# A change to a kernel

A Trainium2 kernel in raw Bass. Each change is traced through the code before it is run; then its result is given, and at the end why.

## The inputs

From the reference program:

~~~python
D_MODEL = 1024
BATCH = 1
SEQ = 512
DEPTH = 1
DEC_BATCH = 1
DEC_SEQ = 512
PAST_LEN = 128
HEAD_DIM = 64
MIX_WIDTH = D_MODEL
A_WIDTH = MIX_WIDTH // 2
B_WIDTH = MIX_WIDTH - A_WIDTH
A_HEADS = A_WIDTH // HEAD_DIM
A_KV_HEADS = A_HEADS // 4
A_GROUP = A_HEADS // A_KV_HEADS
B_HEADS = B_WIDTH // HEAD_DIM
Q_BLOCK = 128
GRID_W = 64
WIN_ROWS = 8
WIN_COLS = 16
ROPE_THETA = 10000.0
ROPE_AXIS_DIM = HEAD_DIM // 2
D_FF = 4 * D_MODEL
EPS = 1e-6
IN_COLS = A_WIDTH + 2 * A_KV_HEADS * HEAD_DIM + 3 * B_WIDTH
kernel_name = "hybrid_gqa_axialrope_natten_encoder"
_drawn_inputs = setup_inputs
def setup_inputs(seed: int = 0) -> dict:
    key = jax.random.key(seed)
    ks = jax.random.split(key, 16)
    f32 = jnp.float32
    def gain(k, shape):
        return (1.0 + 0.02 * jax.random.normal(k, shape)).astype(f32)
    def weight(k, shape, fan_in):
        return (jax.random.normal(k, shape) * fan_in ** -0.5).astype(f32)
    return {
        "x_prompt": jax.random.normal(ks[0], (BATCH, SEQ, D_MODEL), f32),
        "x_sample": jax.random.normal(ks[1], (DEC_BATCH, DEC_SEQ, D_MODEL), f32),
        "norm_attn_g": gain(ks[2], (DEPTH, D_MODEL)),
        "w_in": weight(ks[3], (DEPTH, D_MODEL, IN_COLS), D_MODEL),
        "q_norm_g": gain(ks[4], (DEPTH, HEAD_DIM)),
        "k_norm_g": gain(ks[5], (DEPTH, HEAD_DIM)),
        "nat_rel_bias": (0.1 * jax.random.normal(ks[6], (DEPTH, B_HEADS, 2 * WIN_ROWS - 1, 2 * WIN_COLS - 1))).astype(f32),
        "out_norm_a_g": gain(ks[7], (DEPTH, A_WIDTH)),
        "out_norm_b_g": gain(ks[8], (DEPTH, B_WIDTH)),
        "w_out": weight(ks[9], (DEPTH, MIX_WIDTH, D_MODEL), MIX_WIDTH),
        "norm_mlp_g": gain(ks[10], (DEPTH, D_MODEL)),
        "w_up": weight(ks[11], (DEPTH, D_MODEL, D_FF), D_MODEL),
        "w_down": weight(ks[12], (DEPTH, D_FF, D_MODEL), D_FF),
        "final_norm_g": gain(ks[13], (D_MODEL,)),
    }
def setup_inputs(seed=0):
    import zlib
    import numpy as np
    out = dict(_drawn_inputs(seed))
    spreads = {}
    factors = {'q_norm_g': 5.538,
     'k_norm_g': 4.674,
     'out_norm_a_g': 5.317,
     'out_norm_b_g': 5.513,
     'norm_mlp_g': 3.856,
     'final_norm_g': 2.729}
    for name, (base, spread) in spreads.items():
        noise = np.random.default_rng([zlib.crc32(name.encode()), seed]).standard_normal(out[name].shape)
        drawn = base * np.exp(spread * noise) if base else spread * noise
        out[name] = __import__('jax').numpy.asarray(drawn.astype(out[name].dtype))
    for name, factor in factors.items():
        out[name] = (out[name] * factor).astype(out[name].dtype)
    return out
~~~

## The kernel

This version passes the check below. Parts that the changes do not touch are left out, as marked.

~~~python
from contextlib import ExitStack
import numpy as np
import concourse.bass as bass
from concourse import mybir
F32 = mybir.dt.float32
F32R = mybir.dt.float32r
ALU = mybir.AluOpType
ACT = mybir.ActivationFunctionType
AX_X = mybir.AxisListType.X
P = 128
D = 1024
SEQ = 512
NB = 2
TOK = NB * SEQ
NT = TOK // P
TPB = NT // NB
DT = D // P
HD = 64
AH, KVH, BH = 8, 2, 8
GW, GH = 64, 8
WC = 16
COLS_PER_TILE = P // GH
FF = 4 * D
EPS = 1e-6
QSCALE = HD ** -0.5
# ... lines 26 to 34 left out
BROW, BLEN, BPAD = 2 * WC - 1, 480, 7
NZ = 2 * WC - 1
# ... lines 37 to 40 left out
PC = 512
RAW_SLOTS = 4
W_SLOTS = 4
# ... lines 44 to 52 left out
PAIR_SLOTS = 3
# ... lines 54 to 59 left out
A_BANKS, OB_BANK, PT_BANK, PREP_BANK, OA_BANK, B_BANK = (0, 1, 2), 3, 4, 5, 6, 7
SB_SLOTS, PROB_SLOTS, PTA_SLOTS, PTB_SLOTS = 3, 3, 2 * TPB, 2
BIG = 3.0e38
PREPS = [(None, ("K", 0)), (None, ("Q", 0)), (4, ("Q", 1)), (8, ("Q", 2)), (16, ("Q", 3)), (20, ("K", 1)),
# ... lines 64 to 69 stand in the diff
    return OB_BANK if head == NB * AH - 1 else OA_BANK
def prep_bank(n):
    return PT_BANK if n == 1 else PREP_BANK
def smax_at(s):
# ... lines 74 to 80 left out
def b_at(s, lag=0):
    return s - lag if 0 <= s - lag < NBS else None
A_EVENTS = []
# ... lines 84 to 90 left out
    def __init__(self, what, weight, col0, width, seqs, banks, weave=None, weave_at=1):
        self.what, self.weight, self.col0, self.width = what, weight, col0, width
# ... lines 93 to 143 left out
UP_BANK = {0: 4, 1: 6, 3: 0, 2: 4, 4: 4, 5: 0, 6: 4}
# ... lines 145 to 194 left out
    for axis, pos in enumerate((row, col)):
# ... lines 196 to 210 left out
def encoder_program(nc, xs_in, w_in, bias_tab, w_gains, norm_mlp_gain, final_gain, qk_gains, w_out, w_up, w_down,
                    rope_c, mask_c, ident_c, ys_out):
    with ExitStack() as ctx:
        def sb(name, shape, dt=F32, where=ctx):
            return where.enter_context(nc.sbuf_tensor(name, shape, dt))
        def sem(name):
            return ctx.enter_context(nc.semaphore(name))
        ident = sb("ident", [P, P])
# ... lines 219 to 227 left out
        stat = sb("stat", [P, 4, NT, 2])
        half_ms = sb("half_ms", [P, NT])
        rms = sb("rms", [P, 4, NT, 2])
        rstd = sb("rstd", [P, 4, NT, 2])
        eps = sb("eps", [P, 1])
# ... lines 233 to 275 left out
        out_gain = sb("out_gain", [P, D], F32, space)
# ... lines 277 to 289 left out
        space.close()
        space = ExitStack()
        stg = sb("stg", [P, 4, SEQ], F32R, space)
        space.close()
# ... lines 294 to 300 stand in the diff
        space.close()
        space = ExitStack()
        qkb_1 = sb("qkb_1", [P, 2 * BH * HD // P, SEQ], F32, space)
        qkb_0 = sb("qkb_0", [P, 2 * BH * HD // P, SEQ], F32, space)
        space.close()
        space = ExitStack()
        xr_low = sb("xr_low", [P, TPB, D], F32, space)
        turnA_1 = sb("turnA_1", [P, PTA_SLOTS, SEQ], F32, space)
        space.close()
        xr = sb("xr", [P, NT, D])
# ... lines 311 to 322 left out
        yo = sb("yo", [P, NT, D], F32, space)
# ... lines 324 to 326 left out
        turnA, vsh, qkb = (turnA_0, turnA_1), (vsh_0, vsh_1), (qkb_0, qkb_1)
        k_hh, k_lo1 = (k_hh_0, k_hh_1), (k_lo1_0, k_lo1_1)
        ps = [ctx.enter_context(nc.psum_tensor(f"ps{i}", [P, PC], F32)) for i in range(8)]
        xg_ready = sem("xg_ready")
        half_ready = sem("half_ready")
        prep_turned = sem("prep_turned")
        prep_hi = sem("prep_hi")
        prep_lo = sem("prep_lo")
# ... lines 335 to 340 stand in the diff
        w_landed = [sem(f"w_landed{s}") for s in range(RAW_SLOTS)]
        const_landed = sem("const_landed")
        pool_landed = sem("pool_landed")
        gain_landed = sem("gain_landed")
        mlp_gain_landed = sem("mlp_gain_landed")
        h_summed = sem("h_summed")
        hs_hi = sem("hs_hi")
# ... lines 348 to 363 left out
        act_evac = sem("act_evac")
        dve_evac = sem("dve_evac")
        sumsq = sem("sumsq")
        rms_ready = sem("rms_ready")
        rstd_ready = sem("rstd_ready")
        eps_ready = sem("eps_ready")
        hrms_ready = sem("hrms_ready")
        xn_ready = sem("xn_ready")
# ... lines 372 to 374 left out
        pool_step = sem("pool_step")
# ... lines 376 to 412 left out
        def over(ap, axis, n):
            shape = list(ap.shape)
            return ap.unsqueeze(axis).to_broadcast(shape[:axis] + [n] + shape[axis:])
        def tok_rows(dram, t):
            rows = dram.rearrange("(r c) d -> c r d", r=GH)
            c0 = (t % TPB) * COLS_PER_TILE
            return rows[c0:c0 + COLS_PER_TILE, :, :]
# ... lines 420 to 449 left out
        def wait_weight(eng, c, up, v, kt):
            ph = phase_of(c, up)
            if v in (0, 1, 5):
                eng.wait_ge(b_landed[{0: 0, 1: 2, 5: 3}[v]], 32 * (ph + 1))
            elif v == 6 and not up:
                eng.wait_ge(t4_done, 2 * c + kt + 1)
            else:
                eng.wait_ge(t_done, sum_no(ph, v, kt) + 1)
# ... lines 458 to 468 left out
        def split_waits_raw(eng, n):
            raw = raw_no(n)
            eng.wait_ge(w_landed[raw % RAW_SLOTS], (raw // RAW_SLOTS + 1) * 16)
        def wait_bank(eng, full_before, pos, nbanks, last_piece):
            if pos < nbanks - 1:
                eng.wait_ge(bank_full, full_before + (pos + 1))
            else:
                eng.wait_ge(w_used, last_piece + 1)
# ... lines 477 to 496 left out
        def _(sp):
            def load_x(t, dst, landed):
                sp.dma_start(dst, tok_rows(xs_in[t // TPB], t)).then_inc(landed, 16)
            def load_x_halves(t):
                for h in range(2):
                    cols = slice(h * PC, (h + 1) * PC)
                    sp.dma_start(pj[:, t, cols], tok_rows(xs_in[t // TPB], t)[:, :, cols]).then_inc(x_landed[t], 16)
            def load_piece(n, src, width):
                raw = raw_no(n)
                if raw >= RAW_SLOTS:
                    before = raw - RAW_SLOTS if raw < PIECE_DOWN + RAW_SLOTS else n - RAW_SLOTS
                    sp.wait_ge(lo_split, before + 1)
                dst = w_raw[:, raw % RAW_SLOTS, 0:width]
                if len(src.shape) == 3:
                    dst = dst.rearrange("p (k c) -> p k c", k=2)
                sp.dma_start(dst, src).then_inc(w_landed[raw % RAW_SLOTS], 16)
            def load_pieces(n0, n1):
                for n in range(n0, n1):
                    src, width = w_piece(n)
                    load_piece(n, src, width)
# ... lines 517 to 529 stand in the diff
            sp.dma_start(mask[:, :, :].rearrange("p v z -> p (v z)"), mask_c).then_inc(pool_landed, 16)
            for h in range(BH):
                src = bass.AP(bias_tab.tensor, h * BLEN, [[1, COLS_PER_TILE], [BROW, GH], [1, GH * NZ]])
                sp.dma_start(bias_raw[:, h, :], src).then_inc(pool_landed, 16)
                load_pieces(NT + h, NT + h + 1)
            load_pieces(2 * NT, 3 * NT)
            load_pieces(3 * NT, PIECE_OUT)
            def load_stack(head):
# ... lines 538 to 540 left out
                rows = slice(head % 2 * HD, (head % 2 + 1) * HD)
                landed = stk_landed[head % STK_SLOTS]
                for part, dst in enumerate((slice(0, HD), slice(HD, P))):
                    sp.dma_start(stk_at(head)[dst, 0, :].bitcast(F32), stg[rows, part, :].bitcast(F32)).then_inc(landed, 16)
                    sp.dma_start(stk_at(head)[dst, 1:3, :].bitcast(F32), stg[rows, 2:4, :].bitcast(F32)).then_inc(landed, 16)
            top, bottom = slice(0, HD), slice(HD, P)
# ... lines 547 to 559 left out
            def load_vsh(b, c0, c1, landed):
                t0 = b * TPB
                sp.dma_start(vsh[b][0:64, :, c0:c1], pj[64:P, t0:t0 + 3, TVB + c0:TVB + c1]).then_inc(landed, 16)
                sp.dma_start(vsh[b][64:P, :, c0:c1], pj[0:64, t0 + 1:t0 + 4, TVB + c0:TVB + c1]).then_inc(landed, 16)
# ... lines 564 to 571 left out
            sp.wait_ge(act_evac, ACT0)
            sp.wait_ge(dve_evac, DVE0)
# ... lines 574 to 642 left out
            sp.dma_start(out_gain[:, :], final_gain.to_broadcast([P, D])).then_inc(gain_landed, 16)
            for t, late in STORE_ORDER:
# ... lines 645 to 648 left out
                cols = half_of(t, late)
                sp.dma_start(tok_rows(ys_out[t // TPB], t)[:, :, cols], yo[:, t, cols]).then_inc(y_stored, 16)
            sp.wait_ge(y_stored, 16 * len(STORE_ORDER))
        def norm_no(m, t):
            return m * NT + t - (TPB if m else 0)
        def y_part(t, j):
            if j == 0:
                return pj[:, t, 0:D // 2].rearrange("p (g c) -> p g c", c=2 * HD)
            return pj[:, t, TVB:TMW].rearrange("p (g c) -> p g c", c=A_VW)[:, :, 1:1 + 2 * HD]
        def norm_src(m, t):
            if m == 0:
                return [(pj[:, t, 0:D], 0, D)]
            if m == 1:
                return [(pj[:, t, 0:D // 2].rearrange("p (g c) -> p g c", c=2 * HD), 0, D // 2),
                        (pj[:, t, TVB:TMW].rearrange("p (g c) -> p g c", c=A_VW)[:, :, 1:1 + 2 * HD], D // 2, D)]
            return [(xr[:, t, :], 0, D)]
        def norm_dst(m, t, c0, c1):
            dst = xn[:, t % 2, c0:c1]
            return dst.rearrange("p (g c) -> p g c", c=2 * HD) if m == 1 else dst
        SQ0 = [0, NT, 3 * NT, 4 * NT]
        def norm_src_wait(eng, m, t):
            if m == 0:
                eng.wait_ge(x_landed[t], 32)
            elif m == 1:
                eng.wait_ge(yA_written, AH * (t // TPB + 1))
                eng.wait_ge(yB_written, BH * (t // TPB + 1))
            else:
                eng.wait_ge(dve_evac, DVE0 + NT * (t // TPB) + TPB + t % TPB + 1)
        def act_square(act, m, t):
            norm_src_wait(act, m, t)
# ... lines 679 to 681 left out
            for g, (src, c0, c1) in enumerate(parts):
                nc.scalar.activation(norm_dst(m, t, c0, c1), src, ACT.Square,
                                     accum_out=stat[:, m, t, g:g + 1]).then_inc(sumsq, 1)
            n = len(parts)
# ... lines 686 to 691 stand in the diff
        def hT_part(part, t, j):
            return hT[t // TPB][:, part, 4 * j:4 * j + 4, (t % TPB) * P:(t % TPB + 1) * P]
        def h_hi(k, b, c0, c1):
            return hT[b][:, 0, k, c0:c1]
        def h_lo(k, b, c0, c1):
            return hT[b][:, 1, k, c0:c1]
        def act_hT_hi(act, m, t):
            for j in range(2):
                act.wait_ge(xT_ready, 2 * (m * NT + t) + j + 1)
                nc.scalar.copy(hT_part(0, t, j),
                               norm_bank(m, t, j)[:, :].rearrange("p (d q) -> p d q", q=P)).then_inc(hT_hi_ready, 1)
        def dve_norm(dve, m, t):
            parts = norm_src(m, t)
            e = norm_no(m, t)
            n = len(parts)
            dve.wait_ge(rms_ready, e + 1)
            nc.vector.reciprocal(rstd[:, m, t, 0:n], rms[:, m, t, 0:n]).then_inc(rstd_ready, 1)
            dve.wait_ge(rstd_ready, e + 1)
            if m == 2:
                dve.wait_ge(mlp_gain_landed, 16)
            for g, (src, c0, c1) in enumerate(parts):
                if m == 2:
                    last = nc.vector.scalar_tensor_tensor(norm_dst(m, t, c0, c1), src, rstd[:, m, t, g:g + 1],
                                                          mlp_gain[:, c0:c1], ALU.mult, ALU.mult)
                else:
                    last = nc.vector.tensor_scalar(norm_dst(m, t, c0, c1), src, rstd[:, m, t, g:g + 1], None, ALU.mult)
            last.then_inc(xn_ready, 1)
        def dve_hT_lo(dve, m, t):
            for j in range(2):
                dve.wait_ge(hT_hi_ready, 2 * (m * NT + t) + j + 1)
                nc.vector.tensor_tensor(hT_part(1, t, j),
                                        norm_bank(m, t, j)[:, :].rearrange("p (d q) -> p d q", q=P),
                                        hT_part(0, t, j).bitcast(F32), ALU.subtract).then_inc(hT_lo_ready, 1)
# ... lines 725 to 748 stand in the diff
                first = blk.weave_at
                if first + 1 <= k < first + 1 + TPB:
                    lag(m, b * TPB + k - first - 1)
                for i in range(TPB):
                    if k == (i if i < 2 else first - 1 + i):
                        mine(m, b * TPB + i)
        def piece_gain(n):
            if BLOCKS[n // DT].weight == "w_up":
                return None
            return w_gain[:, {"w_in": 0, "w_out": 1}[BLOCKS[n // DT].weight], n % DT:n % DT + 1]
        def act_split(act, n, slot, width=PC, g=None):
            split_waits_raw(act, n)
            free_slot(act, n)
            if n == 0:
                act.wait_ge(gain_landed, 16)
            src = w_raw[:, raw_no(n) % RAW_SLOTS, 0:width]
            if g is None:
                ins = nc.scalar.copy(w_hi[:, slot, 0:width], src)
            else:
                ins = nc.scalar.mul(w_hi[:, slot, 0:width], src, g)
            ins.then_inc(hi_split, 1)
        def dve_split(dve, n, slot, width=PC, g=None):
            dve.wait_ge(hi_split, n + 1)
            src, hi = w_raw[:, raw_no(n) % RAW_SLOTS, 0:width], w_hi[:, slot, 0:width].bitcast(F32)
            if g is None:
                ins = nc.vector.tensor_tensor(w_lo[:, slot, 0:width], src, hi, ALU.subtract)
            else:
                ins = nc.vector.scalar_tensor_tensor(w_lo[:, slot, 0:width], src, g, hi, ALU.mult, ALU.subtract)
            ins.then_inc(lo_split, 1)
        def evac_dst(blk, t):
            if blk.what == "qa":
                return pj[:, t, TQA:TQA + blk.width].rearrange("p (g c) -> p g c", c=2 * HD)
            if blk.what == "kv":
                return pj[:, t, TKA:TKA + 2 * (2 * HD + 1)].rearrange("p (g c) -> p g c", c=2 * HD + 1)[:, :, 0:2 * HD]
            return pj[:, t, TVB:TMW].rearrange("p (g c) -> p g c", c=A_VW)[:, :, 1:1 + 2 * HD]
        def width_of(n):
            return BLOCKS[n // DT].width if n < PIECE_DOWN else PC
# ... lines 786 to 790 left out
        def wait_vsh(eng, b, h):
            if h == 0:
                eng.wait_ge(vsh_landed[b], 32)
            elif b == 0:
                eng.wait_ge(vsh_rest, 32)
# ... lines 796 to 805 left out
        def _(pe):
# ... lines 807 to 837 left out
            def run_block(i, bank_wait, also=None):
                blk = BLOCKS[i]
                kind = "fm" if blk.what in ("qb", "kb", "up") else "tm"
                paired = blk.what == "up" and blk.weave is None
                for k in range(FIRST_WAVE if i == 0 else 0, DT - 2 if paired else DT):
                    n = i * DT + k
                    pe.wait_ge(lo_split, n + 1)
                    products(n % W_SLOTS, k, DT - 1, kind, (h_hi, h_lo), blk.banks, blk.seqs, bank_wait, blk.width)
                    if blk.weave and blk.weave_at <= k < blk.weave_at + TPB:
                        pe_norm(pe, blk.weave[0], blk.weave[1] * TPB + k - blk.weave_at)
                    if also:
                        also(k)
                if paired:
                    pe.wait_ge(lo_split, (i + 1) * DT)
                    last_two_products(lambda k: (i * DT + k) % W_SLOTS, DT - 1, kind, (h_hi, h_lo), blk.banks,
                                      blk.seqs)
            pe.wait_ge(const_landed, 16)
# ... lines 855 to 857 left out
            def after_norm0(pos, bank):
# ... lines 859 to 878 left out
            pe_norm(pe, 0, TPB)
            def after_tm(evacs):
                def wait(pos, bank):
                    pe.wait_ge(dve_evac if bank % 2 else act_evac, evacs + bank // 2 + 1)
# ... lines 883 to 893 stand in the diff
            def wait_a_bank(ev):
                n = A_EVENT_NO[ev] - len(A_BANKS)
                if n >= 0:
                    what, u = A_EVENTS[n]
                    pe.wait_ge(max_ready if what == "smax" else pA_ready, u + 1)
                else:
                    bank = n + len(A_BANKS)
                    pe.wait_ge(dve_evac if bank % 2 else act_evac, ACT0 - 2 + bank // 2 + 1)
            def turn_prep(n):
                what, m = PREPS[n][1]
                b = m if what == "K" else m // (PAIRS // NB)
                c0 = TKA if what == "K" else (m % (PAIRS // NB)) * P
# ... lines 906 to 908 left out
                for q in range(TPB):
                    last = nc.tensor.transpose(ps[prep_bank(n)][:, q * P:(q + 1) * P], pj[:, b * TPB + q, c0:c0 + P],
                                               ident[:, :])
                last.then_inc(prep_turned, 1)
            def early_turns(k):
                if k == EARLY_TURN:
                    pe.wait_ge(act_evac, ACT0 - 2)
                    pe.wait_ge(dve_evac, DVE0 - 2)
# ... lines 917 to 956 left out
            def turn_b(n):
# ... lines 958 to 962 left out
                for k in range(KW // P):
                    last = nc.tensor.transpose(ps[PT_BANK][:, k * P:(k + 1) * P],
# ... lines 965 to 1065 left out
            def up_seven(c):
# ... lines 1067 to 1073 left out
                for v in UP_ORDER:
# ... lines 1075 to 1077 left out
                    for j in range(2):
                        bank_wait(v, j)
                        for k in range(4):
                            slot = seven_piece(c, v, k // 2) % W_SLOTS
                            cols = slice(j * P, (j + 1) * P)
# ... lines 1083 to 1100 left out
            def down_products(c):
# ... lines 1102 to 1120 left out
                if c == NCHUNK - 1:
                    product(c, 5, 4, added(3), False, True)
                    for v, t in LAST_TAIL:
                        if v == 6:
                            pe.wait_ge(c_added, sum_added(c, 4, t) + 1)
                            nc.tensor.matmul(ps[t][:, :], ident[:, :], xr[:, TPB + t, 0:PC], start=False, stop=False,
# ... lines 1127 to 1132 left out
            for c in range(S_CH):
                if c >= SEVEN:
                    up_seven(c)
                elif c:
# ... lines 1137 to 1139 left out
        def _(act):
            square = lambda m, t: act_square(act, m, t)
            hT_hi_of = lambda m, t: act_hT_hi(act, m, t)
            def take(i):
                blk = BLOCKS[i]
# ... lines 1145 to 1161 stand in the diff
                wait_weight(act, c, False, v, kt)
                free_slot(act, n)
                nc.scalar.copy(w_hi[:, n % W_SLOTS, :], weight(c, False, v, kt)).then_inc(hi_split, 1)
            def seven_high(c, v):
                for kt in range(2):
# ... lines 1167 to 1169 left out
                    nc.scalar.copy(w_hi[:, n % W_SLOTS, :], weight(c, True, v, kt)).then_inc(hi_split, 1)
            def up_high(c, p):
# ... lines 1172 to 1174 left out
                nc.scalar.copy(w_hi[:, n % W_SLOTS, :], w_raw[:, raw_no(n) % RAW_SLOTS, :]).then_inc(hi_split, 1)
            def block_squares(c, blk, kts=(0, 1)):
                for kt in kts:
                    no = square_no(c, blk, kt)
                    if blk == 2:
                        act.wait_ge(seven_full, seven_done(c, 6, kt))
                        src = ps[UP_BANK[6] + kt][:, :]
                    else:
                        act.wait_ge(blocks_made, 6 * (c - SEVEN) + {0: 0, 3: 2, 1: 4}[blk] + kt + 1)
                        src = sqf[:, blk, kt, :]
                    nc.scalar.activation(sqf[:, blk, kt, :], src, ACT.Relu).then_inc(relu_done, 1)
                    act.wait_ge(relu_done, no + 1)
                    nc.scalar.activation(sqf[:, blk, kt, :], sqf[:, blk, kt, :], ACT.Square).then_inc(sq_done, 1)
            def copy_banks(c, v):
                act.wait_ge(uv_lo_ready, 2 * VERS * c)
                for j in range(2):
                    act.wait_ge(seven_full, seven_done(c, v, j))
                    nc.scalar.copy(sqf[:, {0: 0, 3: 3, 2: 1}[v], j, :], ps[UP_BANK[v] + j][:, :]).then_inc(banks_copied, 1)
            def h_high(kt):
                act.wait_ge(h_summed, 8 * kt + 6)
                nc.scalar.copy(s3_hi[:, kt, :], s3_sum[:, kt, :]).then_inc(hs_hi, 1)
                act.wait_ge(h_summed, 8 * kt + 8)
                nc.scalar.copy(s2_hi[:, kt, :], s2_sum[:, kt, :]).then_inc(hs_hi, 1)
            def h_high_s1(kt):
                act.wait_ge(up_full, full_up(1, 7))
                act.wait_ge(h_summed, 32)
                nc.scalar.copy(h_part("S1", 0, kt), s4_sum[:, kt, :]).then_inc(hs_hi, 1)
            def h_high_s4(kt):
                act.wait_ge(h_summed, 32 + 3 * kt + 3)
                nc.scalar.copy(s4_hi[:, kt, :], s4_sum[:, kt, :]).then_inc(hs_hi, 1)
# ... lines 1205 to 1234 left out
            def final_square(t, late):
                if late and t >= TPB:
                    act.wait_ge(down_full, full_down(NCHUNK - 1, 6, t - TPB))
                    src = ps[t - TPB][:, :]
                else:
                    act.wait_ge(c_added, added_of(t, late))
                    src = xr[:, t, half_of(t, late)]
                nc.scalar.activation(junk[:, t, int(late), :], src, ACT.Square,
                                     accum_out=stat[:, 3, t, int(late):int(late) + 1]).then_inc(sumsq, 1)
            def final_root(t):
                act.wait_ge(half_ready, 1 + max(0, t - TPB + 1))
                act.wait_ge(sumsq, late_square_no(t) + 1)
                nc.scalar.activation(rms[:, 3, t, 0:1], stat[:, 3, t, 1:2], ACT.Sqrt, bias=half_ms[:, t:t + 1],
                                     scale=1.0 / D).then_inc(rms_ready, 1)
# ... lines 1249 to 1334 left out
            def prep_high(n, part):
                what, m = PREPS[n][1]
# ... lines 1337 to 1339 left out
                if what == "K":
                    ins = nc.scalar.copy(k_hh[m][rows, part, :], bank[rows, :])
                else:
                    ins = nc.scalar.mul(q_hl[rows, m % PAIR_SLOTS, part, :], bank[rows, :], QSCALE)
                if part == 1:
                    ins.then_inc(prep_hi, 1)
            def run_blocks(i0, i1, at_end):
                for i in range(i0, i1):
                    for k in range(DT):
                        n = i * DT + k + W_SLOTS
                        if i == 0:
                            woven(BLOCKS[i], k, square, hT_hi_of)
                        if k == DT - 1:
                            at_end(i)
                        if i:
                            woven(BLOCKS[i], k, square, hT_hi_of)
# ... lines 1356 to 1358 left out
                        elif i != N_PJ - 1 or n < PIECE_OUT:
                            act_split(act, n, n % W_SLOTS, width_of(n), piece_gain(n))
                        if n == HSUM_AT + NT // 2:
                            act.wait_ge(hstat, 2 * NT)
                            nc.scalar.activation(hss[:, :, :], hss[:, :, :], ACT.Sqrt, bias=eps[:, 0:1],
                                                 scale=1.0 / HD).then_inc(hrms_ready, 1)
                            nc.scalar.activation(half_ms[:, 0:1], eps[:, 0:1], ACT.Exp)
                        if i == N_PJ - 1 and EARLY_HIGH <= k < EARLY_HIGH + EARLY_PREPS:
                            for part in range(2):
# ... lines 1368 to 1374 stand in the diff
                take(i)
            run_blocks(0, N_PJ, pj_end)
            def exp_a(u):
                act.wait_ge(st_done, u + 1)
# ... lines 1379 to 1385 left out
            def exp_b(n):
# ... lines 1387 to 1389 left out
                nc.scalar.activation(probB[:, n % PROB_SLOTS, :], sB[:, n % SB_SLOTS, :], ACT.Exp,
                                     bias=negmax[:, 1, n:n + 1], scale=-1.0).then_inc(pB_ready, 1)
            def copy_turned(n):
# ... lines 1393 to 1395 left out
                nc.scalar.copy(turnB[:, n % PTB_SLOTS, :], ps[PT_BANK][:, 0:KW]).then_inc(turnB_ready, 1)
            def y_square(i):
# ... lines 1398 to 1401 left out
                nc.scalar.activation(sqj[:, i % TPB, :].rearrange("p (g c) -> p g c", c=2 * HD), y_part(t, j),
                                     ACT.Square, accum_out=stat[:, 1, t, j:j + 1]).then_inc(sumsq, 1)
            def y_high(i):
                t, j = i // 2, i % 2
                act.wait_ge(xT_ready, 2 * NT + i + 1)
                nc.scalar.copy(hT_part(0, t, j),
                               ps[PREP_BANK][:, :].rearrange("p (d q) -> p d q", q=P)).then_inc(hT_hi_ready, 1)
            for s in range(NSLOT + 1):
# ... lines 1410 to 1420 left out
                if s == Y_RMS:
                    act.wait_ge(sumsq, SQ0[1] + 2 * TPB)
                    nc.scalar.activation(rms[:, 1, 0:TPB, :], stat[:, 1, 0:TPB, :], ACT.Sqrt, bias=eps[:, 0:1],
                                         scale=2.0 / D).then_inc(yrms_ready, 1)
# ... lines 1425 to 1446 left out
            def early_scale(t):
                act.wait_ge(rstd_ready, norm_no(3, t) + 1)
                act.wait_ge(xg_ready, t + 1)
                cols = half_of(t, False)
                nc.scalar.mul(yo[:, t, cols], yo[:, t, cols], rstd[:, 3, t, 0:1]).then_inc(early_out[0], 1)
# ... lines 1452 to 1468 left out
        def _(dve):
            norm = lambda m, t: dve_norm(dve, m, t)
            hT_lo_of = lambda m, t: dve_hT_lo(dve, m, t)
            def take(i):
                blk = BLOCKS[i]
# ... lines 1474 to 1491 stand in the diff
                nc.vector.tensor_tensor(xr[:, t, half * PC:(half + 1) * PC], ps[bank][:, :],
                                        xr[:, t, half * PC:(half + 1) * PC], ALU.add).then_inc(dve_evac, 1)
            def down_low(c, v, kt):
                n = down_piece(c, v, kt)
                dve.wait_ge(hi_split, n + 1)
                nc.vector.tensor_tensor(w_lo[:, n % W_SLOTS, :], weight(c, False, v, kt),
                                        w_hi[:, n % W_SLOTS, :].bitcast(F32), ALU.subtract).then_inc(lo_split, 1)
            def seven_low(c, v):
                for kt in range(2):
                    n = seven_piece(c, v, kt)
                    dve.wait_ge(hi_split, n + 1)
                    nc.vector.tensor_tensor(w_lo[:, n % W_SLOTS, :], weight(c, True, v, kt),
                                            w_hi[:, n % W_SLOTS, :].bitcast(F32), ALU.subtract).then_inc(lo_split, 1)
            def up_low(c, p):
                n = up_piece(c, p)
                dve.wait_ge(hi_split, n + 1)
                nc.vector.tensor_tensor(w_lo[:, n % W_SLOTS, :], w_raw[:, raw_no(n) % RAW_SLOTS, :],
                                        w_hi[:, n % W_SLOTS, :].bitcast(F32), ALU.subtract).then_inc(lo_split, 1)
# ... lines 1510 to 1766 left out
            def head_sums(t):
                dve.wait_ge(act_evac, 8)
                dve.wait_ge(dve_evac, 8)
# ... lines 1770 to 1772 left out
                nc.vector.tensor_tensor(rt[:, 0, :], qk, qk, ALU.mult).then_inc(hstat, 1)
# ... lines 1774 to 1776 left out
            def head_reciprocals():
                dve.wait_ge(hrms_ready, 1)
                nc.vector.reciprocal(hss[:, :, :], hss[:, :, :]).then_inc(hstat_ready, 1)
            def prep_low(n, part):
                what, m = PREPS[n][1]
# ... lines 1782 to 1785 left out
                if what == "K":
                    ins = nc.vector.tensor_tensor(k_lo1[m][rows, part, :], bank[rows, :],
                                                  k_hh[m][rows, part, :].bitcast(F32), ALU.subtract)
                else:
                    slot = m % PAIR_SLOTS
                    ins = nc.vector.scalar_tensor_tensor(q_hl[other, slot, part, :], bank[rows, :], QSCALE,
                                                         q_hl[rows, slot, part, :].bitcast(F32), ALU.mult,
                                                         ALU.subtract)
                if part == 1:
                    ins.then_inc(prep_lo, 1)
            def run_blocks(i0, i1, at_end):
                for i in range(i0, i1):
                    for k in range(DT):
                        n = i * DT + k + W_SLOTS
                        if i == 0:
                            woven(BLOCKS[i], k, norm, hT_lo_of)
                        if k == DT - 1:
                            at_end(i)
                        if i:
                            woven(BLOCKS[i], k, norm, hT_lo_of)
                        if n >= PIECE_DOWN:
                            if n < PIECE_DOWN + 2:
# ... lines 1808 to 1813 stand in the diff
                        if n == HSUM_AT + NT // 2 + 1:
                            head_reciprocals()
# ... lines 1816 to 1822 stand in the diff
                take(i)
            run_blocks(0, N_PJ, pj_end)
            def row_max(u):
                dve.wait_ge(smax_done, u + 1)
                nc.vector.reduce_max(negmax[:, 0, u:u + 1], a_bank(("smax", u))[:, :], AX_X,
                                     negate=True).then_inc(max_ready, 1)
            def row_shift(head):
# ... lines 1830 to 1833 left out
                for half in range(2):
                    rows = slice(half * HD, (half + 1) * HD)
                    dst = q_hd[free, head % HD_SLOTS, :].rearrange("p (q c) -> p q c", c=P)
                    ins = nc.vector.tensor_tensor(dst[:, :, half * HD:(half + 1) * HD],
                                                  over(ident[rows, rows], 1, TPB),
                                                  over(negmax[rows, 0, u0:u0 + TPB], 2, HD), ALU.mult)
                ins.then_inc(shift_ready, 1)
            def bias_max(n):
# ... lines 1842 to 1847 left out
                nc.vector.tensor_tensor_reduce(
                    sB[:, n % SB_SLOTS, :], ps[B_BANK][:, 0:KW], biasm[:, B_VARIANT[q], h, :],
                    scale=-1.0, scalar=BIG, op0=ALU.add, op1=ALU.min,
                    accum_out=negmax[:, 1, n:n + 1]).then_inc(maxB_ready, 1)
            outs = [0]
            def head_out(g, head):
# ... lines 1854 to 1865 left out
                nc.vector.reciprocal(pinv[:, n, :], o[:, :, s0]).then_inc(inv_ready, 1)
                dve.wait_ge(inv_ready, n + 1)
                y0 = TQA + h * HD if g == "A" else c0 + v0
                nc.vector.tensor_tensor(pj[:, b * TPB:(b + 1) * TPB, y0:y0 + HD], o[:, :, v0:v0 + HD],
                                        over(pinv[:, n, :], 2, HD), ALU.mult).then_inc(
# ... lines 1871 to 1876 left out
            for s in range(NSLOT + 1):
# ... lines 1878 to 1890 left out
                if s == Y_RECIP:
                    dve.wait_ge(yrms_ready, 1)
                    nc.vector.reciprocal(rstd[:, 1, 0:TPB, :], rms[:, 1, 0:TPB, :]).then_inc(yrstd_ready, 1)
# ... lines 1894 to 1914 left out
            for c in range(S_CH):
                if c >= SEVEN:
                    chunk_seven(c)
                elif c:
# ... lines 1919 to 1921 left out
        def _(pool):
            count = [0]
            def step(ins):
                count[0] += 1
                ins.then_inc(pool_step, 1)
# ... lines 1927 to 1932 stand in the diff
            pool.wait_ge(pool_landed, 16 * (3 + BH))
            for v, (w0, z0, n) in enumerate(B_VALID):
                for h in range(BH):
                    fwd = bias_raw[:, h, ::-1].rearrange("p (k z) -> p z k", z=NZ)
                    last = nc.gpsimd.tensor_tensor(
# ... lines 1938 to 1940 left out
            last.then_inc(bias_ready, 1)
            for a in range(4):
                last = nc.gpsimd.tensor_tensor(tab[:, a, :, :], rope[:, a % 2, :, :], over(qkg[:, a, :], 1, TPB),
                                               ALU.mult)
            step(last)
            pool.wait_ge(xT_ready, 2 * NT)
            nc.gpsimd.memset(pj[:, :, TVA:TVA + A_VW:A_VW - 1], 1.0)
            step(nc.gpsimd.memset(pj[:, :, TVB:TMW].rearrange("p t (g c) -> p t g c", c=A_VW)[:, :, :, 0:A_VW:A_VW - 1],
                                  1.0))
            for t in range(NT):
# ... lines 1951 to 1955 left out
                step(nc.gpsimd.tensor_tensor(heads, heads, over(hss[:, t, :], 2, HD), ALU.mult))
                for a, h0, h1 in ((0, 0, AH), (2, AH, AH + KVH)):
# ... lines 1958 to 1960 left out
                    last = nc.gpsimd.tensor_tensor(c, own, over(tab[:, a, q, :], 1, nh), ALU.mult)
# ... lines 1962 to 1964 left out
                    for y in range(2):
                        last = nc.gpsimd.tensor_tensor(out[:, :, :, y, :], halves[:, :, :, 1 - y, :],
                                                       over(sin[:, :, y, :], 1, nh), ALU.mult)
                step(last)
                nc.gpsimd.tensor_tensor(pj[:, t, TKA:TVA], rt[:, 1, TKA:TVA], rt[:, 2, TKA:TVA], ALU.add)
                pair = "p (g h d) -> p g h d"
                nc.gpsimd.tensor_tensor(pj[:, t, 0:TKA].rearrange("p (h g d) -> p g h d", g=2, d=HD),
                                        rt[:, 1, 0:TKA].rearrange(pair, g=2, d=HD),
# ... lines 1973 to 1979 stand in the diff
                    for head in (2 * pair - 2, 2 * pair - 1):
                        pool.wait_ge(stk_landed[head % STK_SLOTS], 64 * (head // STK_SLOTS + 1))
                q, k = qkb[b][:, j, :], qkb[b][:, BH * HD // P + j, :]
# ... lines 1983 to 1996 left out
            for t in range(TPB):
                for j in range(2):
                    nc.gpsimd.tensor_scalar(y_part(t, j), y_part(t, j), rstd[:, 1, t, j:j + 1], None,
                                            ALU.mult).then_inc(y_scaled, 1)
# ... lines 2001 to 2036 left out
            def gain_early(t):
                pool.wait_ge(c_added, added_of(t, False))
                cols = half_of(t, False)
# ... lines 2040 to 2067 left out
    bias = np.asarray(inputs["nat_rel_bias"])[0, :, ::-1, ::-1].reshape(BH, -1)
    bias = np.pad(bias, ((0, 0), (BPAD, BLEN - BPAD - bias.shape[1])))
# ... lines 2070 to 2086 left out
~~~

## The check

Each version is built for the chip and then run in the instruction-level simulator with its race detector on. The run must end, and the outputs must be finite and agree with the reference within bounds. A version can fail by a data race, a semaphore race, a deadlock, NaN or inf, wrong values, a read of memory that it has not written, or a refusal by the build. The simulator fills memory that was never written with NaN and refuses most reads of bytes that still belong to an earlier tile. The race detector takes semaphore waits and drains, with what follows from them, as order. Queue order serves between TensorE's matmuls and transposes, except in the row-tile case below; on another engine it does not order a compute instruction's write after an earlier compute instruction's read, whatever the distance. It also counts as data races, when nothing orders them, two engines on one PSUM bank and 32-partition quadrant, reads included; two matmuls from different row tiles of one tiling mode into one bank and quadrant; and two Pool instructions in which different Q7 cores both read or both write the same 16 partitions, the cores being counted from each operand's start partition. A wait on an engine's compute instruction covers its earlier compute instructions. Most reads of SBUF or PSUM bytes last written under another tensor's name are refused, padding included.

## Change 1, to the kernel above

~~~diff
--- before.py
+++ after.py
@@ -64,6 +64,7 @@
          (24, ("Q", 4)), (32, ("Q", 5)), (40, ("Q", 6)), (48, ("Q", 7))]
 Y_SQUARE, Y_RMS, Y_RECIP, Y_TURN, W_SPLIT = 43, 51, 52, 54, 69
 EARLY_PREPS = 2
+ROW_TURN = 3
 EARLY_TURN, EARLY_HIGH, EARLY_LOW = 2, 4, 5
 PREP_NO = {p: n for n, (_, p) in enumerate(PREPS)}
 def a_out_bank(head):
@@ -294,7 +295,10 @@
         xn = sb("xn", [P, 2, D])
         pj = sb("pj", [P, NT, TMW])
         mlp_gain = sb("mlp_gain", [P, D])
-        pj_pad = sb("pj_pad", [P, 2656])
+        ones = sb("ones", [P, P])
+        diag = sb("diag", [P, TPB, P])
+        rstd_row = sb("rstd_row", [P, SEQ])
+        pj_pad = sb("pj_pad", [P, 2656 - P - 2 * SEQ])
         space = ExitStack()
         mask = sb("mask", [P, 3, NZ * GH], F32, space)
         bias_raw = sb("bias_raw", [P, BH, GH * NZ], F32, space)
@@ -335,6 +339,10 @@
         k_landed = [sem(f"k_landed{b}") for b in range(NB)]
         hd_landed = [sem(f"hd_landed{n}") for n in range(HD_SLOTS)]
         ones_ready = sem("ones_ready")
+        all_ones = sem("all_ones")
+        diag_ready = sem("diag_ready")
+        row_turned = sem("row_turned")
+        row_copied = sem("row_copied")
         stg_ready = sem("stg_ready")
         stk_landed = [sem(f"stk_landed{n}") for n in range(STK_SLOTS)]
         x_landed = [sem(f"x_landed{t}") for t in range(NT)]
@@ -517,13 +525,13 @@
             load_x_halves(0)
             sp.dma_start(w_gain[:, :, :].rearrange("p m d -> p (m d)"), w_gains).then_inc(gain_landed, 16)
             sp.dma_start(ident[:, :], ident_c).then_inc(const_landed, 16)
-            for t in range(1, TPB):
+            load_pieces(0, 1)
+            for t in range(1, NT):
+                if t >= TPB:
+                    load_pieces(t, t + 1)
                 load_x_halves(t)
-                load_pieces(t - 1, t)
-            load_pieces(TPB - 1, RAW_SLOTS)
-            for t in range(TPB, NT):
-                load_x_halves(t)
-            load_pieces(RAW_SLOTS, NT)
+                if t < TPB:
+                    load_pieces(t, t + 1)
             sp.dma_start(rope[:, :, :, :].rearrange("p a t d -> p (a t d)"), rope_c).then_inc(pool_landed, 16)
             sp.dma_start(qkg[:, :, :].rearrange("p a d -> p (a d)"),
                          qk_gains[0:1, :].to_broadcast([P, 4 * HD])).then_inc(pool_landed, 16)
@@ -686,6 +694,14 @@
             act.wait_ge(sumsq, SQ0[m] + (t + 1) * n)
             nc.scalar.activation(rms[:, m, t, 0:n], stat[:, m, t, 0:n], ACT.Sqrt, bias=eps[:, 0:1],
                                  scale=1.0 / (c1 - c0)).then_inc(rms_ready, 1)
+        def act_square_raw(act, t):
+            act.wait_ge(x_landed[t], 32)
+            nc.scalar.activation(qkb_0[:, 2 * t:2 * t + 2, :].rearrange("p h c -> p (h c)"), pj[:, t, 0:D], ACT.Square,
+                                 accum_out=stat[:, 0, t, 0:1]).then_inc(sumsq, 1)
+        def act_root_raw(act):
+            act.wait_ge(sumsq, TPB)
+            nc.scalar.activation(rms[:, 0, 0:TPB, 0], stat[:, 0, 0:TPB, 0], ACT.Sqrt, bias=eps[:, 0:1],
+                                 scale=1.0 / D).then_inc(rms_ready, TPB)
         def norm_bank(m, t, j):
             banks = NORM_BANKS[m, t // TPB]
             return ps[banks[(2 * (t % TPB) + j) % len(banks)]]
@@ -725,24 +741,21 @@
         def pe_norm(pe, m, t):
             e = m * NT + t
             nbanks = len(NORM_BANKS[m, t // TPB])
-            pe.wait_ge(xn_ready, norm_no(m, t) + 1)
+            raw = m == 0 and t < TPB
+            if raw:
+                pe.wait_ge(x_landed[t], 32)
+            else:
+                pe.wait_ge(xn_ready, norm_no(m, t) - TPB + 1)
             if 2 * (t % TPB) >= nbanks:
                 pe.wait_ge(hT_lo_ready, 2 * e - nbanks + 2)
             elif e % TPB == 0 and e:
                 pe.wait_ge(hT_lo_ready, 2 * e)
             for j in range(2):
                 for d in range(4):
+                    cols = slice((4 * j + d) * P, (4 * j + d + 1) * P)
                     last = nc.tensor.transpose(norm_bank(m, t, j)[:, d * P:(d + 1) * P],
-                                               xn[:, t % 2, (4 * j + d) * P:(4 * j + d + 1) * P], ident[:, :])
+                                               pj[:, t, cols] if raw else xn[:, t % 2, cols], ident[:, :])
                 last.then_inc(xT_ready, 1)
-        def norm_alone(m, b, mine, lag, also=None):
-            for t in range(b * TPB, (b + 1) * TPB + 1):
-                if t < (b + 1) * TPB:
-                    mine(m, t)
-                if t > b * TPB:
-                    lag(m, t - 1)
-                    if also:
-                        also(t - 1)
         def woven(blk, k, mine, lag):
             if blk.weave:
                 m, b = blk.weave
@@ -883,11 +896,24 @@
                 return wait
             def after_fm(evacs):
                 def wait(pos, bank):
-                    pe.wait_ge(dve_evac if bank >= 4 else act_evac, evacs + bank % 4 + 1)
+                    pe.wait_ge(act_evac if bank >= 4 else dve_evac, evacs + bank % 4 + 1)
                 return wait
+            def turn_rstd(k):
+                if k == ROW_TURN:
+                    pe.wait_ge(all_ones, 1)
+                    pe.wait_ge(diag_ready, 1)
+                    pe.wait_ge(act_evac, 1)
+                    for t in range(TPB):
+                        last = nc.tensor.matmul(ps[0][:, t * P:(t + 1) * P], ones[:, :], diag[:, t, :], start=True,
+                                                stop=True)
+                    last.then_inc(row_turned, 1)
+            def after_row(pos, bank):
+                if bank == 0:
+                    pe.wait_ge(row_copied, 1)
+                after_tm(0)(pos, bank)
             run_block(0, after_norm0)
-            run_block(1, after_norm0)
-            run_block(2, after_tm(0))
+            run_block(1, after_norm0, turn_rstd)
+            run_block(2, after_row)
             run_block(3, after_tm(4))
             run_block(4, after_fm(8))
             run_block(5, after_fm(12))
@@ -1145,17 +1171,20 @@
                 for pos, bank in enumerate(blk.banks):
                     if blk.what in ("qb", "kb"):
                         j, b = pos // 2, pos % 2
-                        mine, part = b == 0, (4 if blk.what == "kb" else 0) + j
+                        mine, part = b == 1, (4 if blk.what == "kb" else 0) + j
                     else:
                         mine = bank % 2 == 0
                     if not mine:
                         continue
                     wait_bank(act, FULL_BEFORE[i], pos, len(blk.banks), DT * (i + 1) - 1)
+                    src = ps[bank][:, 0:blk.width].rearrange("p (g c) -> p g c", c=2 * HD)
                     if blk.what in ("qb", "kb"):
-                        ins = nc.scalar.mul(qkb[0][:, part, :], ps[bank][:, :], QSCALE if blk.what == "qb" else 1.0)
+                        ins = nc.scalar.mul(qkb[1][:, part, :], ps[bank][:, :], QSCALE if blk.what == "qb" else 1.0)
+                    elif bank < TPB:
+                        act.wait_ge(rstd_ready, TPB)
+                        ins = nc.scalar.mul(evac_dst(blk, bank), src, rstd[:, 0, bank, 0:1])
                     else:
-                        ins = nc.scalar.copy(evac_dst(blk, bank), ps[bank][:, 0:blk.width].rearrange(
-                            "p (g c) -> p g c", c=2 * HD))
+                        ins = nc.scalar.copy(evac_dst(blk, bank), src)
                     ins.then_inc(act_evac, 1)
             def down_high(c, v, kt):
                 n = down_piece(c, v, kt)
@@ -1368,7 +1397,13 @@
                                 prep_high(k - EARLY_HIGH, part)
             act.wait_ge(eps_ready, 1)
             nc.scalar.activation(half_ms[:, 0:1], eps[:, 0:1], ACT.Sqrt)
-            norm_alone(0, 0, square, hT_hi_of, lambda n: act_split(act, n, n % W_SLOTS, width_of(n), piece_gain(n)))
+            for t in range(TPB):
+                hT_hi_of(0, t)
+                act_split(act, t, t % W_SLOTS, width_of(t), piece_gain(t))
+                if t:
+                    act_square_raw(act, t - 1)
+            act_square_raw(act, TPB - 1)
+            act_root_raw(act)
             def pj_end(i):
                 if BLOCKS[i].what == "qb":
                     act.wait_ge(bias_ready, 1)
@@ -1474,18 +1509,23 @@
                 for pos, bank in enumerate(blk.banks):
                     if blk.what in ("qb", "kb"):
                         j, b = pos // 2, pos % 2
-                        mine, part = b == 1, (4 if blk.what == "kb" else 0) + j
+                        mine, part = b == 0, (4 if blk.what == "kb" else 0) + j
                     else:
                         mine = bank % 2 == 1
                     if not mine:
                         continue
                     wait_bank(dve, FULL_BEFORE[i], pos, len(blk.banks), DT * (i + 1) - 1)
+                    src = ps[bank][:, 0:blk.width].rearrange("p (g c) -> p g c", c=2 * HD)
                     if blk.what in ("qb", "kb"):
-                        ins = nc.vector.tensor_scalar(qkb[1][:, part, :], ps[bank][:, :],
-                                                      QSCALE if blk.what == "qb" else 1.0, None, ALU.mult)
+                        dve.wait_ge(row_copied, 1)
+                        ins = nc.vector.scalar_tensor_tensor(qkb[0][:, part, :], ps[bank][:, :],
+                                                             QSCALE if blk.what == "qb" else 1.0, rstd_row[:, :],
+                                                             ALU.mult, ALU.mult)
+                    elif bank < TPB:
+                        dve.wait_ge(rstd_ready, TPB)
+                        ins = nc.vector.tensor_scalar(evac_dst(blk, bank), src, rstd[:, 0, bank, 0:1], None, ALU.mult)
                     else:
-                        ins = nc.vector.tensor_copy(evac_dst(blk, bank), ps[bank][:, 0:blk.width].rearrange(
-                            "p (g c) -> p g c", c=2 * HD))
+                        ins = nc.vector.tensor_copy(evac_dst(blk, bank), src)
                     ins.then_inc(dve_evac, 1)
             def add_residual(full_before, pos, nbanks, last_piece, bank, t, half):
                 wait_bank(dve, full_before, pos, nbanks, last_piece)
@@ -1808,6 +1848,9 @@
                                 down_low(0, 0, n - PIECE_DOWN)
                         elif i != N_PJ - 1 or n < PIECE_OUT:
                             dve_split(dve, n, n % W_SLOTS, width_of(n), piece_gain(n))
+                        if i == 1 and k == ROW_TURN + 1:
+                            dve.wait_ge(row_turned, 1)
+                            nc.vector.tensor_copy(rstd_row[:, :], ps[0][:, :]).then_inc(row_copied, 1)
                         if HSUM_AT <= n < HSUM_AT + NT // 2:
                             head_sums(2 * (n - HSUM_AT))
                             head_sums(2 * (n - HSUM_AT) + 1)
@@ -1816,7 +1859,15 @@
                         if i == N_PJ - 1 and EARLY_LOW <= k < EARLY_LOW + EARLY_PREPS:
                             for part in range(2):
                                 prep_low(k - EARLY_LOW, part)
-            norm_alone(0, 0, norm, hT_lo_of, lambda n: dve_split(dve, n, n % W_SLOTS, width_of(n), piece_gain(n)))
+            for t in range(TPB):
+                hT_lo_of(0, t)
+                dve_split(dve, t, t % W_SLOTS, width_of(t), piece_gain(t))
+            dve.wait_ge(rms_ready, TPB)
+            nc.vector.reciprocal(rstd[:, 0, 0:TPB, 0], rms[:, 0, 0:TPB, 0]).then_inc(rstd_ready, TPB)
+            dve.wait_ge(rstd_ready, TPB)
+            dve.wait_ge(const_landed, 16)
+            nc.vector.tensor_tensor(diag[:, :, :], over(ident[:, :], 1, TPB), over(rstd[:, 0, 0:TPB, 0], 2, P),
+                                    ALU.mult).then_inc(diag_ready, 1)
             def pj_end(i):
                 if BLOCKS[i].what == "qb":
                     dve.wait_ge(bias_ready, 1)
@@ -1927,6 +1978,7 @@
                 pool.wait_ge(pool_step, count[0])
             nc.gpsimd.memset(eps[:, :], EPS).then_inc(eps_ready, 1)
             pool.wait_ge(eps_ready, 1)
+            nc.gpsimd.memset(ones[:, :], 1.0).then_inc(all_ones, 1)
             step(nc.gpsimd.memset(k_lo1_1[HD:P, 0, :].bitcast(F32), 1.0))
             step(nc.gpsimd.memset(k_lo1_1[0:HD, 1, :].bitcast(F32), 1.0))
             step(nc.gpsimd.memset(biasm[:, :, :, :], MASKED))
@@ -1973,7 +2025,7 @@
                                         rt[:, 2, 0:TKA].rearrange(pair, g=2, d=HD), ALU.add).then_inc(rope_done, 1)
             def stage(pair):
                 b, j = pair // (PAIRS // NB), pair % (PAIRS // NB)
-                pool.wait_ge(act_evac if b == 0 else dve_evac, 12 + j + 1)
+                pool.wait_ge(dve_evac if b == 0 else act_evac, 12 + j + 1)
                 if pair == 0:
                     pool.wait_ge(rope_done, NT)
                 else:
~~~

### Trace

1. Hunks in order.
- New constant `ROW_TURN = 3`.
- New SBUF `ones` [P,P], `diag` [P,4,P], `rstd_row` [P,512]; `pj_pad` shrinks.
- New semaphores `all_ones`, `diag_ready`, `row_turned`, `row_copied`.
- SP: x tiles and pieces 0..7 are interleaved differently.
- `act_square_raw` squares raw `pj[:, t, 0:D]` into `qkb_0`, sums into `stat`; `act_root_raw` does one Sqrt, `rms_ready` += 4.
- `pe_norm` transposes `pj` directly for t < 4; `xn_ready` target drops by TPB; `norm_alone` goes.
- PE: `after_fm` swaps engines; `turn_rstd` writes `ps[0]` in block 1; `after_row` gates block 2.
- ACT `take`: `qkb[1]`, and scaling by `rstd` for banks < 4.
- ACT prologue replaced.
- DVE `take`: `qkb[0]` times `rstd_row`, scaling for banks < 4.
- DVE copies `ps[0]` to `rstd_row` at i=1, k=4.
- DVE prologue replaced; builds `diag`.
- Pool memsets `ones`; `stage` swaps its waits.

2. Space. Added words per partition: 128 + 512 + 512 = 1152. The pad becomes 2656 − 128 − 1024 = 1504, and 1504 + 1152 = 2656, so later addresses stay where they were.

3. SP order. New sequence: x0, gain, ident, p0, x1, p1, x2, p2, x3, p3, p4, x4, p5, x5, p6, x6, p7, x7. `load_piece` for raw 4 waits `lo_split >= 1`, up to raw 7 waiting `lo_split >= 4`. Does that close a cycle? DVE's prologue gives `lo_split` t+1 after `hT_lo_of(0, t)` and `hi_split` t+1. ACT gives those after `xT_ready` 2t+2, which of the x tiles needs only those for t ≤ 3, issued before p4. x4..x7 are needed by woven squares, which come after the prologue. The chain ends in x0..x3 and p0..p3, all issued without waits (taking `raw_no(n) = n` here; its body is left out).

4. Counters. `sumsq`: four raw squares give 4, so `act_square(0, 4)` still finds `SQ0[0] + 5` after its own square. `rms_ready` and `rstd_ready` jump 0→4 in one increment; `dve_norm(0, 4)` waits `e + 1 = 5`, reached by the next single increment. The new waits ask for exactly 4. `xn_ready` loses four increments: `norm_no(0,4) − 4 + 1 = 1`, the first `dve_norm`. For m=1, t=4: `norm_no` = 8 + 4 − 4 = 8, target 5, after four m=0 norms plus this one. These agree. Whether there are other waits on `xn_ready`, such as in lines 679 to 681 in `act_square`, is left out.

5. Scratch in `qkb_0`. Regions 2t:2t+2 of 512 words give 1024 words, disjoint for t = 0..3, covering parts 0..7. The space starts afresh after `space.close()`, the same start as `mask` and `bias_raw`. `qkb_1` takes words 0..4095 and `qkb_0` words 4096..8191. `mask` is 3·248 = 744 words and `bias_raw` 8·248 = 1984, total 2728, below 4096. The early write misses both; `xr` lies above. Later DVE writes to `qkb[0]` follow `dve.wait_ge(rms_ready, TPB)`, which follows `act.wait_ge(sumsq, TPB)`, so the overwrite is ordered.

6. Reads of raw `pj` against the evacuation into `pj`. ACT's squares read tile t; ACT's `take(0)` writes tiles 0, 2 after its own `sumsq` wait; DVE's writes to tiles 1, 3 follow `rms_ready >= 4`. PE's transposes of `pj[:, t]` precede ACT's wait on `xT_ready` 2t+2 and DVE's wait on `hT_hi_ready`. Pool's memsets wait `xT_ready >= 16`, behind `xn_ready` for tile 7, behind `rstd_ready`, behind the squares. Every overwrite has a wait in front of it. `eps` is covered by `act.wait_ge(eps_ready, 1)` before the prologue.

7. `diag`. Reads `ident` after `const_landed` 16 and `rstd` after `rstd_ready` 4, both starting at partition 0. diag[p,t,c] = ident[p,c]·rstd[p,t]. The matmul gives out[m, tP+n] = Σ_k diag[k,t,n] = rstd[n,t], the token order of `hT_part` (column (t%4)·P + q). Four `start=True` matmuls on disjoint columns of one bank each overwrite their own columns; the Trainium skill page "PSUM — Partial Sum Buffer" states that `first_mm` clears bits and not data, so earlier columns survive. Operands are plain fp32 in SBUF, output 128 columns.

8. Is `ps[0]` free in block 1? `BLOCKS` is left out. The printed waits bound it: `after_tm(0)` for block 2 asks for `bank // 2 + 1`, at most 4 per engine, so blocks 0 and 1 together yield four evacuations per engine over banks 0..7. The order follows `bank // 2`: block 0 on banks 0..3 (sequence 0), block 1 on banks 4..7. That matches `bank < TPB` as the unnormalised tiles. `pe.wait_ge(act_evac, 1)` covers ACT's read of bank 0 before the matmul writes it. Whether `NORM_BANKS` uses bank 0 during block 1 is left out; the m=0 weave must finish before block 1 consumes `hT[1]`.

9. Cycle around `turn_rstd`. PE at block 1, k=3 needs `lo_split` 12 (made at DVE i=0, k=7, n=11), `act_evac` 1 (ACT `at_end(0)`), `diag_ready` (prologue). DVE at i=1, k=4 splits n=16 into slot 0, last used by piece 12 (PE k=4), then waits `row_turned`, given at k=3. DVE has already made pieces up to 15, so PE is never starved. `row_copied` = 1 then releases bank 0 in `after_row`, provided `products` calls `bank_wait` for bank 0, as `after_tm` requires already. ACT touches bank 0 next only in `take(2)`, after the bank is refilled, so no two engines share it.

10. Swapped feature-major evacuation. pos → b = pos % 2, and the old `after_fm` paired b=0 (ACT) with banks < 4. Now DVE takes b=0 on banks 0..3 and ACT b=1 on 4..7; `after_fm` and `stage` swap accordingly. Counts per engine per block stay 4: 8→12 in block 3, waited as `8 + bank % 4 + 1` in block 4, and 12→16 in block 4, matching `12 + j + 1` in `stage`. `wait_a_bank` uses `bank % 2` for the last projection block, a token-major take whose split is unchanged. The `scalar_tensor_tensor` has one PSUM input, which the same PSUM page allows, one SBUF input and an immediate; `row_copied` orders `rstd_row`.

11. Values. Scaling by rstd commutes with the projection, per partition in token-major banks and per column in feature-major banks. The hi/lo split now acts on raw x of unit scale, so precision is similar. With `blk.width` 512 the new `src` rearrange divides by 128.

12. Weighing. No printed line gives an unordered pair, a cycle or a wrong count. The riskiest new access is the matmul into `ps[0]` mid-block, closed by `pe.wait_ge(act_evac, 1)` before it and `pe.wait_ge(row_copied, 1)` after it; next is the early scratch in `qkb_0`, closed by address and by `rms_ready`. Remaining doubt sits in left-out lines: any unchanged `xn_ready` wait at 679 to 681, other early occupants of `qkb_0`'s bytes, and `NORM_BANKS`. The forecast is a pass.

Verdict before the run: it passes the check (chance of passing: 66 in 100).

### Result

The version failed with a data race.

~~~text
RaceCondition: Serialization hazard (Pool instruction with Q7 core 4 writing SBUF partitions 64-79 then Pool instruction with Q7 core 0 writing SBUF partitions 64-79): the earlier instruction is Pool instruction #6 and engine Pool is only synchronized with Pool instructions through #5 when the current instruction issues; two Q7 cores both reading, or both writing, the same 16 SBUF partitions at the same time can corrupt data and hang the Pool engine (seen on trn2 hardware). Make the Pool engine wait for the earlier instruction's completion before it issues the current one.
Earlier instruction:
I-12573 :  PL Memset wait:S[eps_ready]>=1 out=[dt.float32@ones_set:[[128, 128], [1, 128]]] mode=Const constant=1065353216  update:S[all_ones]++1
Current instruction:
I-12574 :  PL Memset out=[dt.float32@k_lo1_1_set+65536:[[1024, 64], [1, 512]]] mode=Const constant=1065353216  update:S[pool_step]++1
~~~

## Trying a fix

The message sets the Pool memset of `ones` (I-12573, instruction #6) against the next one, of `k_lo1_1[HD:P, 0, :]` (I-12574). The first covers 128 partitions from 0, so Q7 core 4 writes 64-79. The second starts at partition 64, so core 0 writes 64-79. The added `memset(ones)` increments `all_ones`, but Pool never waits for it; `pool.wait_ge(eps_ready, 1)` stands before it and covers only through #5. The next three memsets go through `step`, which waits after its own instruction. One repair is to make Pool wait for the `ones` memset before the half-tile memset issues. A wait on `all_ones` directly behind it does so and keeps the signal PE uses. The diff adds no other Pool compute instruction, so the slip stands nowhere else.

~~~diff
--- before.py
+++ after.py
@@ -1980,4 +1980,5 @@
             pool.wait_ge(eps_ready, 1)
             nc.gpsimd.memset(ones[:, :], 1.0).then_inc(all_ones, 1)
+            pool.wait_ge(all_ones, 1)
             step(nc.gpsimd.memset(k_lo1_1[HD:P, 0, :].bitcast(F32), 1.0))
             step(nc.gpsimd.memset(k_lo1_1[0:HD, 1, :].bitcast(F32), 1.0))
~~~

Pool now issues the `k_lo1_1` memset only after every core has finished `ones`, so cores 4 and 0 cannot both write partitions 64-79. `all_ones` still rises once, to 1, and the wait depends on nothing but Pool's own memset, so no count shifts and no cycle arises. Space is unchanged. The remaining risk is a second fault hidden behind this early one, likely around `qkb_0`, `NORM_BANKS` or a wait in left-out lines; a pass is still the likelier result. Chance of passing: 80 in 100.

The patched version passed the check.

The run confirms that the race is gone and that no second fault showed in the check; the patched version was not run on a chip. The patch cures the fault. It gives up the overlap of the `ones` memset with the next one. Emitting that memset before the `eps` memset would let `pool.wait_ge(eps_ready, 1)` cover both, since a wait on an engine's compute instruction covers its earlier compute instructions; no run tested this.

## Why change 1 failed

The deciding rule comes from the check: cores count from each operand's start partition. Before the change, `pool.wait_ge(eps_ready, 1)` separated the half-height memset from the full-height `eps` memset; the insertion took that wait for itself. The Trainium skill page "GPSIMD Engine Reference" states that consecutive Pool instructions are no barrier between cores. The message says that this can corrupt data and hang the Pool engine, as seen on trn2; this version was not run on a chip.

The trace in hindsight. No step traced the Pool hunk that adds the memset. Step 1 listed "Pool memsets `ones`; `stage` swaps its waits", and step 10 checked only the `stage` waits. Step 12 then claimed "No printed line gives an unordered pair", which is false. Where the trace checked overlaps, as in steps 5 and 6, it followed bytes, whereas the Pool rule concerns partitions and cores across different tensors.

The hunk was enough to show the fault: it prints both memsets with their start partitions, and the wait on `eps_ready` in front of the first, with none between them. `step` attaches `then_inc(pool_step, 1)` after its argument is already emitted, so it puts no wait in front.

The counts in steps 2, 4 and 5 recount correctly (1504 + 1152 = 2656, 744 + 1984 = 2728). Step 5's "`xr` lies above" is false, though the message does not concern it: `xr` is allocated right after a `space.close()`, so by the step's own reading it has the same start as `qkb_1`, and its `NT` × `D` = 8192 words cover `qkb_1` and `qkb_0`. What keeps the early scratch apart from `xr` must be order in time, which the step did not trace; the run of the patched version reported no fault there.

To carry over. When a Pool compute instruction is inserted, compare the start partition of each of its operands with those of every Pool compute instruction that no completion wait separates from it. Where both instructions read, or both write, the same 16 partitions through different cores because those starts differ, a completion wait or an explicit drain must stand between them, even for different tensors. Check whether the insertion has separated an existing wait from the instruction it protected.
